# A change to a kernel

A Trainium2 kernel in Tile. Each change is traced through the code before it is run; then its result is given, and at the end why.

## The inputs

From the reference program:

~~~python
D_MODEL = 1024
BATCH = 1
SEQ = 1024
DEPTH = 1
N_META = 16
D_MIX = D_MODEL
D_SC = D_MIX // 2
D_CF = D_MIX - D_SC
N_GROUPS_SC = 8
N_GROUPS_CF = 8
SC_WIDTH = 3
CF_WIDTH = 31
D_IN = 3 * D_SC + 2 * D_CF
PEER_HEADS = 8
PEER_N_KEYS = 128
PEER_N_EXPERTS = PEER_N_KEYS * PEER_N_KEYS
PEER_D_KEY = 256
PEER_D_HALF = PEER_D_KEY // 2
PEER_TOPK = 16
PEER_CHUNK = 256
EPS = 1e-6
kernel_name = "hymba_conv_peer_block"
_drawn_inputs = setup_inputs
def setup_inputs(seed: int = 0) -> dict:
    key = jax.random.key(seed)
    ks = jax.random.split(key, 20)
    f32 = jnp.float32
    nrm = lambda k, shape, s: (jax.random.normal(k, shape, f32) * s)
    gain = lambda k, shape: 1.0 + 0.02 * jax.random.normal(k, shape, f32)
    return {
        "x": nrm(ks[0], (BATCH, SEQ, D_MODEL), 1.0),
        "meta_tokens": nrm(ks[1], (N_META, D_MODEL), 1.0),
        "norm_mix_g": gain(ks[2], (DEPTH, D_MODEL)),
        "w_in": nrm(ks[3], (DEPTH, D_MODEL, D_IN), D_MODEL ** -0.5),
        "sc_conv_w": nrm(ks[4], (DEPTH, SC_WIDTH, D_SC), SC_WIDTH ** -0.5),
        "cf_conv_w": nrm(ks[5], (DEPTH, CF_WIDTH, D_CF), CF_WIDTH ** -0.5),
        "cf_conv_b": nrm(ks[6], (DEPTH, D_CF), 0.02),
        "cf_ln_g": gain(ks[7], (DEPTH, D_CF)),
        "cf_ln_b": nrm(ks[8], (DEPTH, D_CF), 0.02),
        "out_norm_g_sc": gain(ks[9], (DEPTH, D_SC)),
        "out_norm_g_cf": gain(ks[10], (DEPTH, D_CF)),
        "w_out": nrm(ks[11], (DEPTH, D_MIX, D_MODEL), D_MIX ** -0.5),
        "norm_ffn_g": gain(ks[12], (DEPTH, D_MODEL)),
        "peer_w_q": nrm(ks[13], (DEPTH, D_MODEL, PEER_HEADS * PEER_D_KEY), D_MODEL ** -0.5),
        "peer_sub_keys": nrm(ks[14], (DEPTH, PEER_HEADS, 2, PEER_N_KEYS, PEER_D_HALF), PEER_D_HALF ** -0.5),
        "peer_u": nrm(ks[15], (DEPTH, PEER_N_EXPERTS, D_MODEL), D_MODEL ** -0.5),
        "peer_v": nrm(ks[16], (DEPTH, PEER_N_EXPERTS, D_MODEL), PEER_HEADS ** -0.5),
        "final_norm_g": gain(ks[17], (D_MODEL,)),
    }
def setup_inputs(seed=0):
    import zlib
    import numpy as np
    out = dict(_drawn_inputs(seed))
    spreads = {}
    factors = {'cf_ln_g': 8.695,
     'cf_ln_b': 9.595,
     'out_norm_g_sc': 10.845,
     'out_norm_g_cf': 9.925,
     'norm_ffn_g': 10.172,
     'final_norm_g': 8.335}
    for name, (base, spread) in spreads.items():
        noise = np.random.default_rng([zlib.crc32(name.encode()), seed]).standard_normal(out[name].shape)
        drawn = base * np.exp(spread * noise) if base else spread * noise
        out[name] = __import__('jax').numpy.asarray(drawn.astype(out[name].dtype))
    for name, factor in factors.items():
        out[name] = (out[name] * factor).astype(out[name].dtype)
    return out
~~~

## The kernel

This version passes the check below.

~~~python
import numpy as np
from contextlib import ExitStack
import concourse.bacc as bacc
import concourse.bass as bass
import concourse.tile as tile
from concourse import mybir
from concourse.bass_utils import run_bass_kernel_spmd
from concourse.masks import make_identity
F32 = mybir.dt.float32
F32R = mybir.dt.float32r
BF16 = mybir.dt.bfloat16
I32 = mybir.dt.int32
U16 = mybir.dt.uint16
AF = mybir.ActivationFunctionType
OP = mybir.AluOpType
AX = mybir.AxisListType
PSUM = bass.MemoryType.PSUM
DRAM = bass.MemoryType.DRAM
P = 128
D = 1024
KD = D // P
SEQ = 1024
META = 16
C = 512
SCW = 3
CFW = 31
HALO = CFW - 1
HEADS = 8
NK = 128
TOPK = 16
HK = HEADS * TOPK
EPS = 1e-6
NEG = -3.0e38
SLOTS = 64
ND = 5
NG = SEQ // P - ND
NT = ND + NG
GRP = 4
GB_T = 64
GB, LAG = 7, 5
AHEAD = range(1, NK, 8)
RATE = 0.7
BATCH = {7: 0, 11: 4, 13: 6, 15: 7}
STEP = 6
LEAD = 4
def segments(n):
    m = -(-n // 512)
    step = -(-n // m)
    step += step % 2
    return [slice(i, min(i + step, n)) for i in range(0, n, step)]
class Block:
    def __init__(self, ctx, tc, t):
        self.ctx, self.tc, self.nc, self.t = ctx, tc, tc.nc, t
        self.n = 0
        self.last = {}
        self.const = ctx.enter_context(self.pool("const", 1))
        self.small = ctx.enter_context(self.pool("small", 2))
        self.keep = ctx.enter_context(self.pool("keep", 1))
        self.ptr = ctx.enter_context(self.pool("ptr", 2, space=PSUM))
        self.pmm = ctx.enter_context(self.pool("pmm", 2, space=PSUM))
        self.pms = ctx.enter_context(self.pool("pms", 4, space=PSUM))
        self.dram = ctx.enter_context(self.pool("dram", 1, space=DRAM))
    def pool(self, name, bufs, right=False, **kw):
        self.n += 1
        if "space" not in kw:
            kw["reuse_waits"] = "tile"
        if right:
            kw["side"] = "right"
        return self.tc.tile_pool(name=f"{name}{self.n}", bufs=bufs, **kw)
    def name(self, s):
        self.n += 1
        return f"{s}_{self.n}"
    def tile(self, pool, shape, dt, tag, bufs=None):
        kw = {} if bufs is None else {"bufs": bufs}
        return pool.tile(shape, dt, tag=tag, name=self.name(tag), **kw)
    def constants(self):
        nc, t, const = self.nc, self.t, self.const
        self.ident = self.tile(const, [P, P], F32, "ident")
        make_identity(nc, self.ident)
        self.identb = self.tile(const, [P, P], BF16, "identb")
        nc.scalar.copy(self.identb, self.ident)
        self.ones = self.tile(const, [P, P], F32, "ones")
        nc.vector.memset(self.ones, 1.0 / C)
        nrow = SCW + CFW + 5
        with self.pool("vec", 1) as vec:
            rows = self.tile(vec, [P, C], F32, "rows")
            nc.scalar.dma_start(rows[0:SCW], t["sc_conv_w"][0])
            nc.scalar.dma_start(rows[SCW:SCW + CFW], t["cf_conv_w"][0])
            for i, k in enumerate(("cf_conv_b", "cf_ln_g", "cf_ln_b", "out_norm_g_sc", "out_norm_g_cf")):
                r = SCW + CFW + i
                nc.scalar.dma_start(rows[r:r + 1], t[k][0:1])
            self.cols = self.tile(const, [P, 4, nrow], F32, "cols")
            ps = self.tile(self.ptr, [P, 4, P], F32, "tr")
            for c in range(4):
                nc.tensor.transpose(ps[:, c, :nrow], rows[:nrow, c * P:(c + 1) * P], self.ident[:nrow, :nrow])
            nc.vector.tensor_copy(self.cols, ps[:, :, :nrow])
        self.h_d = self.tile(self.dram, [SEQ, D], F32, "hd")
        self.x_d = self.tile(self.dram, [NG * P, D], F32, "xd")
        self.p_d = self.tile(self.dram, [len(AHEAD), P, ND * P], F32, "pd")
        self.g_d = self.tile(self.dram, [NK // 2, NK, ND * P // GB_T, 2, GB_T], F32, "gd")
    def gain(self, pool, ap):
        g = self.tile(pool, [P, D], F32, "gain")
        self.nc.scalar.dma_start(g, ap.broadcast_to([P, D]))
        return g
    def rsqrt(self, out, ms, scale, n, pool, tag):
        nc = self.nc
        p = out.shape[0]
        a = self.tile(pool, [P, n], F32, tag + "a")[:p]
        nc.vector.tensor_scalar(a, ms, scale, EPS, op0=OP.mult, op1=OP.add)
        s = self.tile(pool, [P, n], F32, tag + "s")[:p]
        nc.scalar.activation(s, a, AF.Sqrt)
        nc.vector.reciprocal(s, s)
        nc.vector.tensor_tensor(a, a, s, op=OP.mult)
        nc.vector.tensor_tensor(a, a, s, op=OP.mult)
        nc.vector.tensor_scalar(a, a, -0.5, 1.5, op0=OP.mult, op1=OP.add)
        nc.vector.tensor_tensor(out, s, a, op=OP.mult)
    def row_norms(self, rows, g):
        nc, n = self.nc, len(rows)
        ss, r = (self.tile(self.small, [P, NT], F32, tag)[:, :n] for tag in ("ss", "rs"))
        if any(p < P for _, _, p in rows):
            nc.vector.memset(ss, 1.0)
        for i, (dst, src, p) in enumerate(rows):
            nc.scalar.activation(dst, src, AF.Square, accum_out=ss[:p, i:i + 1])
        self.rsqrt(r, ss, 1.0 / D, n, self.small, "rq")
        for i, (dst, src, p) in enumerate(rows):
            nc.vector.scalar_tensor_tensor(dst, src, r[:p, i:i + 1], g[:p], op0=OP.mult, op1=OP.mult)
    def split(self, hi, lo, src, scale=None, eng=None):
        nc = self.nc
        eng = eng or nc.vector
        if scale is None:
            nc.scalar.copy(hi, src)
            self.mark(eng.tensor_tensor(lo, src, hi.bitcast(F32), op=OP.subtract))
        else:
            nc.scalar.activation(hi, src, AF.Copy, scale=scale)
            nc.vector.scalar_tensor_tensor(lo, src, scale, hi.bitcast(F32), op0=OP.mult, op1=OP.subtract)
    def rows_to_T(self, dst, src, col, p=P):
        nc = self.nc
        hi, lo = dst
        for q in range(2):
            ps = self.tile(self.ptr, [P, 4, P], F32, "tr")
            for k in range(4):
                nc.tensor.transpose(ps[:, k, :p], src[:, (4 * q + k) * P:(4 * q + k + 1) * P], self.ident[:p, :p])
            self.split(hi[:, 4 * q:4 * q + 4, col:col + p], lo[:, 4 * q:4 * q + 4, col:col + p], ps[:, :, :p])
    def weight(self, src, pool=None, eng=None):
        a = src.shape[1]
        raw, hi, lo = (self.tile(pl, [P, D], dt, tag, bufs=2).rearrange("p (a b) -> p a b", a=a)
                       for pl, dt, tag in ((self.wst, F32, "wraw"), (pool or self.wst, F32R, "whi"),
                                           (pool or self.wst, F32R, "wlo")))
        with self.tc.high_priority(offset=400):
            self.nc.sync.dma_start(raw, src)
            self.split(hi, lo, raw, eng=eng)
        return hi, lo
    def mm3(self, ps, lhs, rhs, ks, first=True, final=True):
        (lh, ll), (rh, rl) = lhs, rhs
        n = len(ks)
        for i, (a, b) in enumerate(ks):
            self.nc.tensor.matmul(ps, lh(a), rh(b), start=first and i == 0, stop=False)
            self.nc.tensor.matmul(ps, lh(a), rl(b), start=False, stop=False)
            last = self.nc.tensor.matmul(ps, ll(a), rh(b), start=False, stop=final and i == n - 1)
        self.mark(last)
    def pair(self, pool, n, tag):
        return [self.tile(pool, [P, KD, n], F32R, tag + s) for s in ("hi", "lo")]
    def front(self, route_ctx):
        nc, t, cw = self.nc, self.t, self.cols
        V = nc.vector
        hi_pri = lambda: self.tc.high_priority(offset=400)
        N = META + SEQ
        segs = segments(N)
        acts_ctx = self.pool("acts", 1)
        acts = acts_ctx.__enter__()
        xT = self.pair(acts, N, "a")
        with self.pool("rows", 4) as rows:
            gmix = self.tile(rows, [P, D], F32, "gmix", bufs=1)
            nc.scalar.dma_start(gmix, t["norm_mix_g"][0:1].broadcast_to([P, D]))
            todo = [(t["meta_tokens"], META, 0)]
            todo += [(t["x"][0, i * P:(i + 1) * P], P, META + i * P) for i in range(NT)]
            for a, b in ((0, 2), (2, 5), (5, NT + 1)):
                batch = []
                for src, p, col in todo[a:b]:
                    xt = self.tile(rows, [P, D], F32, "x", bufs=NT + 1)[:p]
                    nc.sync.dma_start(xt, src)
                    batch.append((self.tile(rows, [P, D], F32, "xn")[:p], xt, p))
                self.row_norms(batch, gmix)
                for (xn, _, p), (_, _, col) in zip(batch, todo[a:b]):
                    self.rows_to_T(xT, xn, col, p)
        w_in = t["w_in"][0].rearrange("(k p) n -> p k n", p=P)
        def proj(blk, use):
            wh, wl = self.weight(w_in[:, :, blk * P:(blk + 1) * P])
            for s in segs:
                ps = self.tile(self.pms, [P, 512], F32, "ms")[:, :s.stop - s.start]
                self.mm3(ps, (lambda a: wh[:, a, :], lambda a: wl[:, a, :]),
                         (lambda b: xT[0][:, b, s], lambda b: xT[1][:, b, s]), [(k, k) for k in range(KD)])
                with hi_pri():
                    use(s, ps)
        with self.pool("conv", 1) as conv:
            cf = self.tile(conv, [P, 4, SEQ], F32, "cf")
            early_ctx = self.pool("early", 1, right=True)
            early = early_ctx.__enter__()
            sc = self.tile(early, [P, 4, SEQ], F32, "sc")
            us = {}
            def cf_proj(b):
                sg = self.tile(conv, [P, N], F32, "sg", bufs=2)
                proj(16 + b, lambda s, ps: nc.scalar.activation(sg[:, s], ps, AF.Sigmoid))
                u = us[b] = self.tile(early, [P, HALO + N], F32, "uz", bufs=2)
                V.memset(u[:, :HALO], 0.0)
                proj(12 + b, lambda s, ps: V.tensor_tensor(
                    u[:, HALO + s.start:HALO + s.stop], ps, sg[:, s], op=OP.mult))
            def cf_conv(b):
                y = cf[:, b, :]
                for k in range(CFW):
                    src = us[b][:, META + k:META + k + SEQ]
                    w = cw[:, b, SCW + k:SCW + k + 1]
                    if k == 0:
                        V.tensor_scalar(y, src, w, cw[:, b, SCW + CFW:SCW + CFW + 1], op0=OP.mult, op1=OP.add)
                    else:
                        V.scalar_tensor_tensor(y, src, w, y, op0=OP.mult, op1=OP.add)
            def short_conv(b):
                cg = self.tile(conv, [P, N], F32, "sg", bufs=2)
                proj(8 + b, lambda s, ps: nc.scalar.copy(cg[:, s], ps))
                z = self.tile(early, [P, SCW - 1 + N], F32, "z")
                V.memset(z[:, :SCW - 1], 0.0)
                proj(b, lambda s, ps: V.tensor_tensor(
                    z[:, SCW - 1 + s.start:SCW - 1 + s.stop], ps, cg[:, s], op=OP.mult))
                y = sc[:, b, :]
                with hi_pri():
                    for k in range(SCW):
                        src = z[:, META + k:META + k + SEQ]
                        w = cw[:, b, k:k + 1]
                        if k == 0:
                            V.tensor_scalar(y, src, w, None, op0=OP.mult)
                        else:
                            V.scalar_tensor_tensor(y, src, w, y, op0=OP.mult, op1=OP.add)
                def gated(s, ps):
                    a = max(s.start, META)
                    yv = y[:, a - META:s.stop - META]
                    V.tensor_tensor(yv, yv, ps[:, a - s.start:], op=OP.mult)
                proj(4 + b, gated)
            cf_proj(0)
            for b in range(4):
                if b < 3:
                    cf_proj(b + 1)
                short_conv(b)
                cf_conv(b)
            ys = self.pair(acts, N, "a")
            pq = self.tile(self.pms, [P, 512], F32, "ms")
            iw = SCW + CFW
            rs = self.tile(self.keep, [P, 2, NT], F32, "rscf")
            def to_ys(half, src):
                for b in range(4):
                    for s in segments(SEQ):
                        sq = self.tile(conv, [P, N], F32, "sg", bufs=2)
                        nc.scalar.square(sq[:, s], src[:, b, s])
                        for i in range(s.start // P, s.stop // P):
                            o = half * 64 + b * 16 + i
                            nc.tensor.matmul(pq[:, o:o + 1], sq[:, i * P:(i + 1) * P], self.ones[:, 0:1],
                                             start=True, stop=True)
                        self.split(ys[0][:, half * 4 + b, s], ys[1][:, half * 4 + b, s], src[:, b, s],
                                   cw[:, b, iw + 3 + half:iw + 4 + half])
                sm = self.tile(self.small, [P, NT], F32, "smt")
                V.tensor_reduce(sm, pq[:, half * 64:half * 64 + 64].rearrange("p (b i) -> p i b", b=4)[:, :NT, :],
                                axis=AX.X, op=OP.add)
                self.rsqrt(rs[:, half, :], sm, 1.0, NT, self.small, "rw")
            to_ys(0, sc)
            early_ctx.__exit__(None, None, None)
            right = self.ctx.enter_context(ExitStack())
            hp = right.enter_context(self.pool("h", 1, right=True))
            w_out = t["w_out"][0].rearrange("(k p) n -> p k n", p=P)
            hs = []
            for i in range(NT):
                h = self.tile(hp, [P, D], F32, f"h{i}")
                nc.sync.dma_start(h, t["x"][0, i * P:(i + 1) * P])
                hs.append(h)
            W = 256
            def project(half, cb, i, w):
                ps = self.tile(self.pmm, [P, 512], F32, "mm")[:, :W]
                sl = slice(i * P, (i + 1) * P)
                self.mm3(ps, (lambda a: ys[0][:, a, sl], lambda a: ys[1][:, a, sl]),
                         (lambda b: w[0][:, b, :], lambda b: w[1][:, b, :]),
                         [(4 * half + k, k) for k in range(4)])
                hv = hs[i][:, cb * W:(cb + 1) * W]
                V.scalar_tensor_tensor(hv, ps, rs[:, half, i:i + 1], hv, op0=OP.mult, op1=OP.add)
            def first_half():
                for cb in range(D // W):
                    w = self.weight(w_out[:, 0:4, cb * W:(cb + 1) * W])
                    for i in range(NT):
                        project(0, cb, i, w)
                        yield
            first = first_half()
            def beside(n):
                for _ in range(n):
                    next(first, None)
            beside(STEP)
            for s in segments(SEQ):
                n = s.stop - s.start
                pm = self.tile(self.pms, [P, 512], F32, "ms")[:, :n]
                for b in range(4):
                    nc.tensor.matmul(pm, self.ones, cf[:, b, s], start=b == 0, stop=b == 3)
                beside(STEP)
                for b in range(4):
                    V.tensor_tensor(cf[:, b, s], cf[:, b, s], pm, op=OP.subtract)
                pv = self.tile(self.pms, [P, 512], F32, "ms")[:, :n]
                for b in range(4):
                    sq = self.tile(conv, [P, N], F32, "sg", bufs=2)[:, :n]
                    nc.scalar.square(sq, cf[:, b, s])
                    nc.tensor.matmul(pv, self.ones, sq, start=b == 0, stop=b == 3)
                beside(STEP)
                rstd = self.tile(conv, [P, n], F32, "rstd")
                self.rsqrt(rstd, pv, 1.0, n, conv, "ln")
                for b in range(4):
                    y = cf[:, b, s]
                    V.tensor_tensor(y, y, rstd, op=OP.mult)
                    nc.scalar.activation(y, y, AF.Silu, bias=cw[:, b, iw + 2:iw + 3], scale=cw[:, b, iw + 1:iw + 2])
            to_ys(1, cf)
            for _ in first:
                pass
        more = right.enter_context(self.pool("more", 1, right=True))
        rows = right.enter_context(self.pool("rows2", 2, right=True))
        gffn = self.tile(rows, [P, D], F32, "gffn", bufs=1)
        nc.scalar.dma_start(gffn, t["norm_ffn_g"][0:1].broadcast_to([P, D]))
        w = [self.weight(w_out[:, 4:8, cb * W:(cb + 1) * W], more if cb < 2 else None) for cb in range(D // W)]
        def norm(tiles, nT, base):
            batch = [(self.tile(rows, [P, D], F32, "xn"), hs[i], P) for i in tiles]
            self.row_norms(batch, gffn)
            for i, (xn, _, _) in zip(tiles, batch):
                nc.sync.dma_start(self.h_d[i * P:(i + 1) * P], hs[i])
                if base:
                    nc.sync.dma_start(self.x_d[(i - base) * P:(i - base + 1) * P], xn)
                self.rows_to_T(nT, xn, (i - base) * P)
        for i in range(NT):
            for cb in range(D // W):
                project(1, cb, i, w[cb])
            if 0 < i <= ND:
                norm([i - 1], self.nT, 0)
        acts_ctx.__exit__(None, None, None)
        self.route = route_ctx.__enter__()
        nT_ctx = self.pool("nTg", 1)
        nT = [self.nT, self.pair(nT_ctx.__enter__(), NG * P, "m")]
        for i in range(ND, NT):
            norm([i], nT[1], ND)
        right.close()
        w_q = t["peer_w_q"][0].rearrange("(k p) n -> p k n", p=P)
        route = self.route
        scan_ctx = self.pool("scan", 2)
        scan = self.scan = scan_ctx.__enter__()
        self.iota16 = self.tile(route, [P, TOPK, HK], BF16, "iota16", bufs=1)
        nc.gpsimd.iota(self.iota16, pattern=[[1, TOPK], [0, HK]], base=0, channel_multiplier=0,
                       allow_small_or_imprecise_dtypes=True)
        self.kT = self.tile(scan, [P, 2 * HEADS, P], F32, "kT", bufs=1)
        keys = t["peer_sub_keys"][0].rearrange("h s n d -> n (h s) d")
        for q in range(2):
            kr = self.tile(self.wst, [P, D], F32, "wraw")
            krv = kr.rearrange("p (j d) -> p j d", j=8)
            nc.sync.dma_start(krv, keys[:, q * 8:(q + 1) * 8])
            for r in range(2):
                ps = self.tile(self.ptr, [P, 4, P], F32, "tr")
                for j in range(4):
                    nc.tensor.transpose(ps[:, j, :], krv[:, 4 * r + j, :], self.ident)
                nc.scalar.copy(self.kT[:, q * 8 + 4 * r:q * 8 + 4 * r + 4, :], ps)
        val = [self.tile(scan, [P, 2, HEADS, TOPK], F32, f"val{i}", bufs=1) for i in range(NT)]
        ind = [self.tile(route, [P, 2, HEADS, TOPK], U16, f"ind{i}", bufs=1) for i in range(NT)]
        best = [self.tile(route, [P, HEADS, TOPK], F32, f"best{i}", bufs=1) for i in range(NT)]
        slot = [self.tile(route, [P, HEADS, TOPK], U16, f"slot{i}", bufs=1) for i in range(NT)]
        runs = []
        for a, b in ((0, ND), (ND, NT)):
            m = -(-(b - a) // 4)
            cut = [a + (b - a) * z // m for z in range(m + 1)]
            runs += [(a, range(lo, hi)) for lo, hi in zip(cut, cut[1:])]
        for j in range(2 * HEADS):
            wh, wl = self.weight(w_q[:, :, j * P:(j + 1) * P], eng=nc.gpsimd)
            for base, idx in runs:
                n = len(idx) * P
                src = nT[base > 0]
                c0 = (idx[0] - base) * P
                ps = self.tile(self.pmm, [P, 512], F32, "mm")[:, :n]
                self.mm3(ps, (lambda a: wh[:, a, :], lambda a: wl[:, a, :]),
                         (lambda b: src[0][:, b, c0:c0 + n], lambda b: src[1][:, b, c0:c0 + n]),
                         [(a, a) for a in range(KD)])
                qT = self.tile(scan, [P, 512], F32, "qT")[:, :n]
                nc.scalar.copy(qT, ps)
                psc = self.tile(self.pms, [P, 512], F32, "ms").rearrange("p (i n) -> p i n", i=4)
                for m in range(len(idx)):
                    nc.tensor.matmul(psc[:, m, :], qT[:, m * P:(m + 1) * P], self.kT[:, j, :], start=True, stop=True)
                for m, i in enumerate(idx):
                    s2 = self.tile(scan, [P, NK], F32, "s2")
                    self.top16(val[i][:, j % 2, j // 2, :], ind[i][:, j % 2, j // 2, :], psc[:, m, :], s2)
                    if j in BATCH:
                        self.best_pairs(slice(BATCH[j], j // 2 + 1), val[i], best[i], slot[i])
                    if j == 2 * HEADS - 1 and i == 0:
                        first = self.experts((0, ind[0], best[0], slot[0]))
        scan_ctx.__exit__(None, None, None)
        nT_ctx.__exit__(None, None, None)
        return first, [(i, ind[i], best[i], slot[i]) for i in range(1, NT)]
    def top16(self, v, ix, s, s2):
        nc = self.nc
        nc.vector.max(v[:, 0:8], s)
        nc.vector.max_index(ix[:, 0:8], v[:, 0:8], s)
        nc.vector.match_replace(s2, v[:, 0:8], s, NEG)
        nc.vector.max(v[:, 8:16], s2)
        nc.vector.max_index(ix[:, 8:16], v[:, 8:16], s2)
    def best_pairs(self, hs, val, best, slot):
        V = self.nc.vector
        n = hs.stop - hs.start
        cand = self.tile(self.scan, [P, n, SLOTS], F32, "cand")
        v1, v2 = val[:, 0, hs], val[:, 1, hs]
        V.tensor_tensor(cand[:, :, 0:16], v1[:, :, 0:1].to_broadcast([P, n, 16]), v2, op=OP.add)
        for a, m, w, i0 in ((16, 3, 8, 1), (40, 4, 4, 4)):
            V.tensor_tensor(cand[:, :, a:a + m * w].rearrange("p h (i j) -> p h i j", i=m),
                            v1[:, :, i0:i0 + m].unsqueeze(3).to_broadcast([P, n, m, w]),
                            v2[:, :, 0:w].unsqueeze(2).to_broadcast([P, n, m, w]), op=OP.add)
        V.tensor_tensor(cand[:, :, 56:64], v1[:, :, 8:16], v2[:, :, 0:1].to_broadcast([P, n, 8]), op=OP.add)
        for h in range(n):
            s2 = self.tile(self.scan, [P, NK], F32, "s2")[:, :SLOTS]
            self.top16(best[:, hs.start + h, :], slot[:, hs.start + h, :], cand[:, h, :], s2)
    def experts(self, r, pool=None):
        nc = self.nc
        ti, ind, best, slot = r
        mk = lambda tag, dt=F32: self.tile(self.route, [P, HK], dt, tag, bufs=1)
        s = slot.rearrange("p h k -> p (h k)")
        V = nc.vector
        a, b = mk("ra", U16), mk("rb", U16)
        pi, pj = mk("pi"), mk("pj")
        V.tensor_scalar(a, s, 3, None, op0=OP.logical_shift_right)
        V.tensor_scalar(b, s, 2, None, op0=OP.logical_shift_right)
        V.tensor_scalar(pi, a, -1.0, 0.0, op0=OP.add, op1=OP.max)
        V.scalar_tensor_tensor(pi, b, -6.0, pi, op0=OP.add, op1=OP.max)
        V.scalar_tensor_tensor(pi, s, -48.0, pi, op0=OP.add, op1=OP.max)
        f, g = mk("rf"), mk("rg")
        V.tensor_scalar(a, s, 3, None, op0=OP.bitwise_and)
        V.scalar_tensor_tensor(pj, s, 56.0, a, op0=OP.is_lt, op1=OP.mult)
        V.tensor_scalar(a, s, 4, None, op0=OP.bitwise_and)
        V.scalar_tensor_tensor(f, s, 40.0, a, op0=OP.is_lt, op1=OP.mult)
        V.tensor_scalar(b, s, 8, None, op0=OP.bitwise_and)
        V.scalar_tensor_tensor(g, s, 16.0, b, op0=OP.is_lt, op1=OP.mult)
        V.tensor_tensor(pj, pj, f, op=OP.add)
        V.tensor_tensor(pj, pj, g, op=OP.add)
        lst = self.tile(self.route, [P, 2, TOPK, HEADS], BF16, "lst", bufs=1)
        nc.scalar.copy(lst.rearrange("p l m h -> p l h m"), ind)
        pos = self.tile(self.route, [P, 2, 1, HK], BF16, "pos", bufs=1)
        nc.scalar.copy(pos[:, 0, 0].rearrange("p (k h) -> p h k", h=HEADS), pi.rearrange("p (h k) -> p h k", h=HEADS))
        nc.scalar.copy(pos[:, 1, 0].rearrange("p (k h) -> p h k", h=HEADS), pj.rearrange("p (h k) -> p h k", h=HEADS))
        oh = self.tile(self.route, [P, 2 * TOPK, HK], BF16, "oh", bufs=1)
        for l in range(2):
            ol = oh[:, l * TOPK:(l + 1) * TOPK]
            V.tensor_tensor(ol, pos[:, l].to_broadcast([P, TOPK, HK]), self.iota16, op=OP.is_equal)
        ov = oh.rearrange("p m (k h) -> p m k h", h=HEADS)
        V.tensor_tensor(ov, ov, lst.rearrange("p l m h -> p (l m) h").unsqueeze(2).to_broadcast(
            [P, 2 * TOPK, TOPK, HEADS]), op=OP.mult)
        gate = self.tile(self.route, [P, HEADS, TOPK], F32, "gate")
        V.tensor_tensor(gate, best, best[:, :, 0:1].to_broadcast([P, HEADS, TOPK]), op=OP.subtract)
        nc.scalar.activation(gate, gate, AF.Exp)
        sm = self.tile(self.route, [P, HEADS], F32, "gsum")
        V.tensor_reduce(sm, gate, axis=AX.X, op=OP.add)
        V.reciprocal(sm, sm)
        out = self.tile(pool or self.route, [P, HK], F32, "gates", bufs=NG if pool else 2)
        V.tensor_tensor(out.rearrange("p (k h) -> p h k", h=HEADS), gate,
                        sm.unsqueeze(2).to_broadcast([P, HEADS, TOPK]), op=OP.mult)
        return ti, oh, out
    def token_experts(self, r):
        ti, oh, gate = self.experts(r, self.keep)
        ps = self.tile(self.pmm, [P, 512], F32, "mm")[:, :2 * HK].rearrange("p (l k) -> p l k", l=2)
        for l in range(2):
            for m in range(TOPK):
                self.nc.tensor.matmul(ps[:, l], self.identb, oh[:, l * TOPK + m], start=m == 0, stop=m == TOPK - 1)
        e = self.tile(self.keep, [P, 2, HK], F32, "e", bufs=NG)
        self.nc.scalar.copy(e, ps)
        return ti, e[:, 0], e[:, 1], gate
    def after(self, ins):
        last = self.last.get(ins.ins.engine)
        if last is not None:
            self.tc.add_manual_dep(ins.ins, last.ins.name, mybir.DependencyInfo(
                mybir.DependencyClass.NoSync, mybir.DependencyReason.DATA), reason="pace")
    def mark(self, ins):
        self.last[ins.ins.engine] = ins
        return ins
    def stream(self, routes):
        pend = []
        for issue, use in self.gather_steps(routes):
            pend.append(use)
            issue()
            if len(pend) > LAG:
                pend.pop(0)()
            yield
        for use in pend:
            use()
            yield
    def gather_steps(self, routes):
        for r in routes:
            w = []
            yield from self.gather_up(r, w)
            yield from self.gather_down(r, w)
    def gather_constants(self):
        self.gfin = self.tile(self.ga, [P, D], F32, "gfin", bufs=1)
        self.nc.scalar.dma_start(self.gfin, self.t["final_norm_g"].rearrange("(o d) -> o d", o=1).broadcast_to([P, D]))
    def fetch(self, table, ix):
        g = self.tile(self.gb, [P, D], F32, "g")
        self.nc.gpsimd.indirect_dma_start(out=g, out_offset=None, in_=self.t[table][0],
                                          in_offset=bass.IndirectOffsetOnAxis(ap=ix, axis=0))
        return g
    def gather_up(self, r, res):
        nc = self.nc
        ti, e1, e2, gate = r
        b = {}
        def setup():
            b["x"] = self.tile(self.ga, [P, D], F32, "row")
            nc.sync.dma_start(b["x"], self.x_d[(ti - ND) * P:(ti - ND + 1) * P])
            b["ix"] = self.tile(self.ga, [P, HK], I32, "ix")
            res.append(b["ix"])
            nc.vector.scalar_tensor_tensor(b["ix"], e1, float(NK), e2, op0=OP.mult, op1=OP.add)
            b["act"] = self.tile(self.ga, [P, HK], F32, "act")
        def step(k):
            def issue():
                if k == 0:
                    setup()
                b[k] = self.fetch("peer_u", b["ix"][:, k:k + 1])
            def use():
                ut = b.pop(k)
                self.after(nc.vector.scalar_tensor_tensor(ut, ut, 1.0, b["x"], op0=OP.mult, op1=OP.mult,
                                                          accum_out=b["act"][:, k:k + 1]))
                if k == HK - 1:
                    w = self.tile(self.ga, [P, HK], F32, "w")
                    nc.scalar.activation(w, b["act"], AF.Gelu_apprx_tanh)
                    nc.vector.tensor_tensor(w, w, gate, op=OP.mult)
                    res.append(w)
            return issue, use
        for k in range(HK):
            yield step(k)
    def gather_down(self, r, res):
        nc = self.nc
        ti = r[0]
        b = {}
        def step(k):
            def issue():
                if k == 0:
                    b["h"] = self.tile(self.ga, [P, D], F32, "row")
                    nc.sync.dma_start(b["h"], self.h_d[ti * P:(ti + 1) * P])
                b[k] = self.fetch("peer_v", res[0][:, k:k + 1])
            def use():
                self.after(nc.vector.scalar_tensor_tensor(b["h"], b.pop(k), res[1][:, k:k + 1], b["h"],
                                                          op0=OP.mult, op1=OP.add))
                if k == HK - 1:
                    self.finish(ti, b["h"])
            return issue, use
        for k in range(HK):
            yield step(k)
    def finish(self, ti, h):
        o = self.tile(self.ga, [P, D], F32, "row")
        self.row_norms([(o, h, P)], self.gfin)
        self.nc.sync.dma_start(self.t["out"][0, ti * P:(ti + 1) * P], o)
    def gate_matrix(self, nxt, routes):
        nc, V = self.nc, self.nc.vector
        W, X, B = 8, 5, GB_T
        with self.pool("gm", 2, right=True) as gm:
            iota = self.tile(gm, [P, NK], F32, "iota", bufs=1)
            nc.gpsimd.iota(iota, pattern=[[1, NK]], base=0, channel_multiplier=0,
                           allow_small_or_imprecise_dtypes=True)
            io = iota.unsqueeze(1).to_broadcast([P, W, NK])
            iob = self.tile(gm, [P, NK, X], BF16, "iob", bufs=1)
            nc.gpsimd.iota(iob, pattern=[[1, NK], [0, X]], base=0, channel_multiplier=0,
                           allow_small_or_imprecise_dtypes=True)
            ahead, due = self.hidden_ahead(gm), 0.0
            for _ in range(LEAD):
                next(ahead)
            for n in range(ND):
                _, oh, gate = nxt
                ps = self.tile(self.pms, [P, 512], F32, "ms").rearrange("p (i t) -> p i t", i=4)
                for l in range(2):
                    for m in range(TOPK):
                        nc.tensor.matmul(ps[:, l, :], oh[:, l * TOPK + m], self.identb,
                                         start=m == 0, stop=m == TOPK - 1)
                nc.tensor.transpose(ps[:, 2, :], gate, self.ident)
                if n < len(routes):
                    nxt = self.experts(routes[n])
                eT = self.tile(gm, [P, 3, P], F32, "eT")
                nc.scalar.copy(eT, ps[:, :3, :])
                e1b = self.tile(gm, [P, P], BF16, "e1b")
                nc.scalar.copy(e1b, ps[:, 0, :])
                for q in range(P // W):
                    if q * W % B == 0:
                        st = self.tile(gm, [P, NK, B], F32, "st")
                    tk = slice(W * q, W * q + W)
                    o2, o1 = (self.tile(gm, [P, W, NK], F32, s) for s in ("o2", "o1"))
                    V.tensor_tensor(o2, io, ps[:, 1, tk].unsqueeze(2).to_broadcast([P, W, NK]), op=OP.is_equal)
                    ob = self.tile(gm, [P, NK, X], BF16, "ob")
                    V.tensor_tensor(ob, iob, e1b[:, W * q:W * q + X].unsqueeze(1).to_broadcast([P, NK, X]),
                                    op=OP.is_equal)
                    for m in range(W):
                        c = W * q + m
                        if m < X:
                            nc.scalar.activation(o1[:, m, :], ob[:, :, m], AF.Copy, scale=eT[:, 2, c:c + 1])
                        else:
                            nc.gpsimd.tensor_scalar(o1[:, m, :], iota, eT[:, 0, c:c + 1], eT[:, 2, c:c + 1],
                                            op0=OP.is_equal, op1=OP.mult)
                    for z in range(W // 4):
                        pg = self.tile(self.pmm, [P, 512], F32, "mm").rearrange("p (t e) -> p t e", t=4)
                        for m in range(4):
                            nc.tensor.matmul(pg[:, m, :], o2[:, 4 * z + m, :], o1[:, 4 * z + m, :],
                                             start=True, stop=True)
                        c = (W * q + 4 * z) % B
                        nc.scalar.copy(st[:, :, c:c + 4].rearrange("p e t -> p t e"), pg)
                    due += RATE
                    while due >= 1:
                        next(ahead, None)
                        due -= 1
                    if (q + 1) * W % B == 0:
                        blk = (n * P + q * W) // B
                        for a in range(4):
                            nc.sync.dma_start(
                                self.g_d[a * 16:a * 16 + 16, :, blk].rearrange("c p b t -> p c (b t)"),
                                st[:, a * 32:a * 32 + 32, :].rearrange("p (c b) t -> p c (b t)", b=2))
            for _ in ahead:
                pass
    def load(self, table, c):
        r = self.tile(self.de, [P, D], F32, "raw", bufs=3)
        self.nc.sync.dma_start(r, self.t[table][0, c * NK:(c + 1) * NK])
        return r
    def prep_u(self, c, q):
        if q == 0:
            self.raw = self.load("peer_u", c)
        ps = self.tile(self.ptr, [P, 4, P], F32, "tr")
        for k in range(4):
            self.nc.tensor.transpose(ps[:, k, :], self.raw[:, (4 * q + k) * P:(4 * q + k + 1) * P], self.ident)
        uT = [self.tile(self.de, [P, 4, P], F32R, "u" + s, bufs=3) for s in ("hi", "lo")]
        self.split(*uT, ps)
        return uT
    def hidden(self, ps, uT, q, s):
        (hi, lo), (xh, xl) = uT, self.nT
        self.mm3(ps, (lambda a: hi[:, a, :], lambda a: lo[:, a, :]), (lambda b: xh[:, b, s], lambda b: xl[:, b, s]),
                 [(k, 4 * q + k) for k in range(4)], q == 0, q == 1)
    def hidden_ahead(self, pool):
        T = ND * P
        segs = segments(T)
        uT = self.prep_u(AHEAD[0], 0)
        for i, c in enumerate(AHEAD):
            pu = [self.tile(self.pms, [P, 512], F32, "ms")[:, :s.stop - s.start] for s in segs]
            for q in range(2):
                cur = uT
                for s, ps in zip(segs, pu):
                    self.hidden(ps, cur, q, s)
                    if q == 1:
                        p = self.tile(pool, [P, segs[0].stop], F32, "pa")[:, :s.stop - s.start]
                        self.nc.scalar.activation(p, ps, AF.Gelu_apprx_tanh)
                        self.nc.sync.dma_start(self.p_d[i, :, s], p)
                    if s is segs[0]:
                        if q == 0:
                            uT = self.prep_u(c, 1)
                        elif i + 1 < len(AHEAD):
                            uT = self.prep_u(AHEAD[i + 1], 0)
                    yield
    def dense(self, stream):
        nc, t, V = self.nc, self.t, self.nc.vector
        T = ND * P
        def advance(n):
            for _ in range(n):
                next(stream, None)
        de = self.de
        with self.pool("dn", 2, right=True) as dn:
            acc = self.tile(dn, [P, ND, D], F32, "acc", bufs=1)
            for i in range(ND):
                nc.sync.dma_start(acc[:, i, :], self.h_d[i * P:(i + 1) * P])
            segs = segments(T)
            pend = []
            def down(final=False):
                for i in range(ND):
                    for q in range(2):
                        po = self.tile(self.pms, [P, 512], F32, "ms")
                        tk, dd = slice(i * P, (i + 1) * P), slice(q * 512, (q + 1) * 512)
                        self.mm3(po, (lambda a: pend[a][0][:, tk], lambda a: pend[a][1][:, tk]),
                                 (lambda b: pend[b][2][:, dd], lambda b: pend[b][3][:, dd]),
                                 [(a, a) for a in range(GRP)])
                        self.mark(V.tensor_tensor(acc[:, i, dd], acc[:, i, dd], po, op=OP.add))
                        advance(1 + (i + q) % 3 // 2)
                    if final:
                        self.finish(i, acc[:, i, :])
            main = [c for c in range(NK) if c not in AHEAD]
            uT = [self.prep_u(main[0], q) for q in range(2)]
            for c in range(NK):
                if c % 2 == 0:
                    gg = self.tile(de, [P, T // GB_T, 2, GB_T], F32, "g")
                    nc.sync.dma_start(gg, self.g_d[c // 2])
                g = gg[:, :, c % 2, :]
                p = self.tile(dn, [P, T], F32, "p")
                ph, pl = (self.tile(dn, [P, T], F32R, "p" + s, bufs=GRP + 1) for s in ("hi", "lo"))
                def weigh(s):
                    pv = p[:, s].rearrange("p (b t) -> p b t", t=GB_T)
                    V.tensor_tensor(pv, pv, g[:, s.start // GB_T:s.stop // GB_T], op=OP.mult)
                    self.split(ph[:, s], pl[:, s], p[:, s])
                if c in AHEAD:
                    nc.sync.dma_start(p, self.p_d[AHEAD.index(c)])
                    for s in segs:
                        weigh(s)
                    advance(2)
                else:
                    main.pop(0)
                    pu = [self.tile(self.pmm, [P, 512], F32, "mm")[:, :s.stop - s.start] for s in segs]
                    for q in range(2):
                        for s, ps in zip(segs, pu):
                            self.hidden(ps, uT[q], q, s)
                            if q == 1:
                                nc.scalar.activation(p[:, s], ps, AF.Gelu_apprx_tanh)
                                weigh(s)
                                advance(1)
                        if main:
                            uT[q] = self.prep_u(main[0], q)
                        if q == 0:
                            advance(1)
                if len(pend) == GRP:
                    down()
                    pend = []
                vh, vl = (self.tile(dn, [P, D], F32R, "v" + s, bufs=GRP) for s in ("hi", "lo"))
                self.split(vh, vl, self.load("peer_v", c))
                pend.append((ph, pl, vh, vl))
            for _ in stream:
                pass
            down(True)
def body(tc, t):
    with ExitStack() as ctx:
        b = Block(ctx, tc, t)
        b.constants()
        b.nT = b.pair(ctx.enter_context(b.pool("nT", 1)), ND * P, "n")
        route_ctx = b.pool("route", 2)
        with b.pool("wst", 2, right=True) as b.wst:
            first, routes = b.front(route_ctx)
        b.de = ctx.enter_context(b.pool("de", 2, right=True))
        b.gate_matrix(first, routes[:ND - 1])
        gather = [b.token_experts(r) for r in routes[ND - 1:]]
        route_ctx.__exit__(None, None, None)
        b.ga = ctx.enter_context(b.pool("ga", 2))
        b.gb = ctx.enter_context(b.pool("gb", GB))
        b.gather_constants()
        b.last = {}
        b.dense(b.stream(gather))
_INS = ["x", "meta_tokens", "norm_mix_g", "w_in", "sc_conv_w", "cf_conv_w", "cf_conv_b", "cf_ln_g", "cf_ln_b",
        "out_norm_g_sc", "out_norm_g_cf", "w_out", "norm_ffn_g", "peer_w_q", "peer_sub_keys", "peer_u", "peer_v",
        "final_norm_g"]
def kernel(**inputs):
    nc = bacc.Bacc("TRN2", target_bir_lowering=False, num_devices=1)
    arrays, t = {}, {}
    for name in _INS:
        a = np.ascontiguousarray(inputs[name])
        arrays[f"in_{name}_dram"] = a
        t[name] = nc.dram_tensor(f"in_{name}_dram", a.shape, mybir.dt.from_np(a.dtype), kind="ExternalInput").ap()
    t["out"] = nc.dram_tensor("out_0_dram", (1, SEQ, D), F32, kind="ExternalOutput").ap()
    with tile.TileContext(nc) as tc:
        body(tc, t)
    r = run_bass_kernel_spmd(nc, [arrays], core_ids=[0])
    return r.results[0]["out_0_dram"]
~~~

## The check

Each version is built for the chip and then run in the instruction-level simulator with its race detector on. The run must end, and the outputs must be finite and agree with the reference within bounds. A version can fail by a data race, a semaphore race, a deadlock, NaN or inf, wrong values, a read of memory that it has not written, or a refusal by the build. The simulator fills memory that was never written with NaN and refuses most reads of bytes that still belong to an earlier tile. Tile gives a tile its slot at its first write; tiles of one tag take their slots in the order in which the code first writes them, while other ready work may be reordered; a deadlock over slots is found when the kernel is built.

## Change 1, to the kernel above

~~~diff
--- before.py
+++ after.py
@@ -43,6 +43,7 @@
 BATCH = {7: 0, 11: 4, 13: 6, 15: 7}
 STEP = 6
 LEAD = 4
+HEAD = 4
 def segments(n):
     m = -(-n // 512)
     step = -(-n // m)
@@ -114,13 +115,14 @@
         nc.vector.tensor_tensor(a, a, s, op=OP.mult)
         nc.vector.tensor_scalar(a, a, -0.5, 1.5, op0=OP.mult, op1=OP.add)
         nc.vector.tensor_tensor(out, s, a, op=OP.mult)
-    def row_norms(self, rows, g):
+    def row_norms(self, rows, g, pool):
         nc, n = self.nc, len(rows)
         ss, r = (self.tile(self.small, [P, NT], F32, tag)[:, :n] for tag in ("ss", "rs"))
         if any(p < P for _, _, p in rows):
             nc.vector.memset(ss, 1.0)
         for i, (dst, src, p) in enumerate(rows):
-            nc.scalar.activation(dst, src, AF.Square, accum_out=ss[:p, i:i + 1])
+            sq = self.tile(pool, [P, D], F32, "sq")[:p] if dst is src else dst
+            nc.scalar.activation(sq, src, AF.Square, accum_out=ss[:p, i:i + 1])
         self.rsqrt(r, ss, 1.0 / D, n, self.small, "rq")
         for i, (dst, src, p) in enumerate(rows):
             nc.vector.scalar_tensor_tensor(dst, src, r[:p, i:i + 1], g[:p], op0=OP.mult, op1=OP.mult)
@@ -143,7 +145,7 @@
             self.split(hi[:, 4 * q:4 * q + 4, col:col + p], lo[:, 4 * q:4 * q + 4, col:col + p], ps[:, :, :p])
     def weight(self, src, pool=None, eng=None):
         a = src.shape[1]
-        raw, hi, lo = (self.tile(pl, [P, D], dt, tag, bufs=2).rearrange("p (a b) -> p a b", a=a)
+        raw, hi, lo = (self.tile(pl, [P, D], dt, tag, bufs=3 if pl is pool else 2).rearrange("p (a b) -> p a b", a=a)
                        for pl, dt, tag in ((self.wst, F32, "wraw"), (pool or self.wst, F32R, "whi"),
                                            (pool or self.wst, F32R, "wlo")))
         with self.tc.high_priority(offset=400):
@@ -169,7 +171,7 @@
         acts_ctx = self.pool("acts", 1)
         acts = acts_ctx.__enter__()
         xT = self.pair(acts, N, "a")
-        with self.pool("rows", 4) as rows:
+        with self.pool("rows", 2) as rows:
             gmix = self.tile(rows, [P, D], F32, "gmix", bufs=1)
             nc.scalar.dma_start(gmix, t["norm_mix_g"][0:1].broadcast_to([P, D]))
             todo = [(t["meta_tokens"], META, 0)]
@@ -179,8 +181,8 @@
                 for src, p, col in todo[a:b]:
                     xt = self.tile(rows, [P, D], F32, "x", bufs=NT + 1)[:p]
                     nc.sync.dma_start(xt, src)
-                    batch.append((self.tile(rows, [P, D], F32, "xn")[:p], xt, p))
-                self.row_norms(batch, gmix)
+                    batch.append((xt, xt, p))
+                self.row_norms(batch, gmix, rows)
                 for (xn, _, p), (_, _, col) in zip(batch, todo[a:b]):
                     self.rows_to_T(xT, xn, col, p)
         w_in = t["w_in"][0].rearrange("(k p) n -> p k n", p=P)
@@ -317,26 +319,26 @@
         rows = right.enter_context(self.pool("rows2", 2, right=True))
         gffn = self.tile(rows, [P, D], F32, "gffn", bufs=1)
         nc.scalar.dma_start(gffn, t["norm_ffn_g"][0:1].broadcast_to([P, D]))
-        w = [self.weight(w_out[:, 4:8, cb * W:(cb + 1) * W], more if cb < 2 else None) for cb in range(D // W)]
-        def norm(tiles, nT, base):
-            batch = [(self.tile(rows, [P, D], F32, "xn"), hs[i], P) for i in tiles]
-            self.row_norms(batch, gffn)
-            for i, (xn, _, _) in zip(tiles, batch):
-                nc.sync.dma_start(self.h_d[i * P:(i + 1) * P], hs[i])
-                if base:
-                    nc.sync.dma_start(self.x_d[(i - base) * P:(i - base + 1) * P], xn)
-                self.rows_to_T(nT, xn, (i - base) * P)
-        for i in range(NT):
+        w = [self.weight(w_out[:, 4:8, cb * W:(cb + 1) * W], more if cb < 3 else None) for cb in range(D // W)]
+        def norm(i):
+            nc.sync.dma_start(self.h_d[i * P:(i + 1) * P], hs[i])
+            self.row_norms([(hs[i], hs[i], P)], gffn, rows)
+            if i >= ND:
+                nc.sync.dma_start(self.x_d[(i - ND) * P:(i - ND + 1) * P], hs[i])
+        order = [*range(ND, NT), *range(ND)]
+        for n, i in enumerate(order):
             for cb in range(D // W):
                 project(1, cb, i, w[cb])
-            if 0 < i <= ND:
-                norm([i - 1], self.nT, 0)
+            norm(i)
+            if i > 0 and i < ND:
+                self.rows_to_T(self.nT, hs[i - 1], (i - 1) * P)
         acts_ctx.__exit__(None, None, None)
         self.route = route_ctx.__enter__()
         nT_ctx = self.pool("nTg", 1)
         nT = [self.nT, self.pair(nT_ctx.__enter__(), NG * P, "m")]
         for i in range(ND, NT):
-            norm([i], nT[1], ND)
+            self.rows_to_T(nT[1], hs[i], (i - ND) * P)
+        self.rows_to_T(self.nT, hs[ND - 1], (ND - 1) * P)
         right.close()
         w_q = t["peer_w_q"][0].rearrange("(k p) n -> p k n", p=P)
         route = self.route
@@ -366,6 +368,9 @@
             cut = [a + (b - a) * z // m for z in range(m + 1)]
             runs += [(a, range(lo, hi)) for lo, hi in zip(cut, cut[1:])]
         for j in range(2 * HEADS):
+            last = j == 2 * HEADS - 1
+            if last:
+                eT = self.key_bank()
             wh, wl = self.weight(w_q[:, :, j * P:(j + 1) * P], eng=nc.gpsimd)
             for base, idx in runs:
                 n = len(idx) * P
@@ -385,11 +390,12 @@
                     self.top16(val[i][:, j % 2, j // 2, :], ind[i][:, j % 2, j // 2, :], psc[:, m, :], s2)
                     if j in BATCH:
                         self.best_pairs(slice(BATCH[j], j // 2 + 1), val[i], best[i], slot[i])
-                    if j == 2 * HEADS - 1 and i == 0:
-                        first = self.experts((0, ind[0], best[0], slot[0]))
+                    if last and i == 0:
+                        with hi_pri():
+                            first = self.experts((0, ind[0], best[0], slot[0]))
         scan_ctx.__exit__(None, None, None)
         nT_ctx.__exit__(None, None, None)
-        return first, [(i, ind[i], best[i], slot[i]) for i in range(1, NT)]
+        return (eT, first), [(i, ind[i], best[i], slot[i]) for i in range(1, NT)]
     def top16(self, v, ix, s, s2):
         nc = self.nc
         nc.vector.max(v[:, 0:8], s)
@@ -544,9 +550,11 @@
             yield step(k)
     def finish(self, ti, h):
         o = self.tile(self.ga, [P, D], F32, "row")
-        self.row_norms([(o, h, P)], self.gfin)
+        self.row_norms([(o, h, P)], self.gfin, None)
         self.nc.sync.dma_start(self.t["out"][0, ti * P:(ti + 1) * P], o)
-    def gate_matrix(self, nxt, routes):
+    def key_bank(self):
+        return self.tile(self.pms, [P, 512], F32, "ms").rearrange("p (i t) -> p i t", i=4)
+    def gate_matrix(self, first, routes):
         nc, V = self.nc, self.nc.vector
         W, X, B = 8, 5, GB_T
         with self.pool("gm", 2, right=True) as gm:
@@ -561,8 +569,10 @@
             for _ in range(LEAD):
                 next(ahead)
             for n in range(ND):
-                _, oh, gate = nxt
-                ps = self.tile(self.pms, [P, 512], F32, "ms").rearrange("p (i t) -> p i t", i=4)
+                if n == 0:
+                    ps, (_, oh, gate) = first
+                else:
+                    ps, (_, oh, gate) = self.key_bank(), nxt
                 for l in range(2):
                     for m in range(TOPK):
                         nc.tensor.matmul(ps[:, l, :], oh[:, l * TOPK + m], self.identb,
@@ -575,28 +585,29 @@
                 e1b = self.tile(gm, [P, P], BF16, "e1b")
                 nc.scalar.copy(e1b, ps[:, 0, :])
                 for q in range(P // W):
-                    if q * W % B == 0:
-                        st = self.tile(gm, [P, NK, B], F32, "st")
-                    tk = slice(W * q, W * q + W)
-                    o2, o1 = (self.tile(gm, [P, W, NK], F32, s) for s in ("o2", "o1"))
-                    V.tensor_tensor(o2, io, ps[:, 1, tk].unsqueeze(2).to_broadcast([P, W, NK]), op=OP.is_equal)
-                    ob = self.tile(gm, [P, NK, X], BF16, "ob")
-                    V.tensor_tensor(ob, iob, e1b[:, W * q:W * q + X].unsqueeze(1).to_broadcast([P, NK, X]),
-                                    op=OP.is_equal)
-                    for m in range(W):
-                        c = W * q + m
-                        if m < X:
-                            nc.scalar.activation(o1[:, m, :], ob[:, :, m], AF.Copy, scale=eT[:, 2, c:c + 1])
-                        else:
-                            nc.gpsimd.tensor_scalar(o1[:, m, :], iota, eT[:, 0, c:c + 1], eT[:, 2, c:c + 1],
-                                            op0=OP.is_equal, op1=OP.mult)
-                    for z in range(W // 4):
-                        pg = self.tile(self.pmm, [P, 512], F32, "mm").rearrange("p (t e) -> p t e", t=4)
-                        for m in range(4):
-                            nc.tensor.matmul(pg[:, m, :], o2[:, 4 * z + m, :], o1[:, 4 * z + m, :],
-                                             start=True, stop=True)
-                        c = (W * q + 4 * z) % B
-                        nc.scalar.copy(st[:, :, c:c + 4].rearrange("p e t -> p t e"), pg)
+                    with self.tc.high_priority(offset=400 if n == 0 and q < HEAD else 0):
+                        if q * W % B == 0:
+                            st = self.tile(gm, [P, NK, B], F32, "st")
+                        tk = slice(W * q, W * q + W)
+                        o2, o1 = (self.tile(gm, [P, W, NK], F32, s) for s in ("o2", "o1"))
+                        V.tensor_tensor(o2, io, ps[:, 1, tk].unsqueeze(2).to_broadcast([P, W, NK]), op=OP.is_equal)
+                        ob = self.tile(gm, [P, NK, X], BF16, "ob")
+                        V.tensor_tensor(ob, iob, e1b[:, W * q:W * q + X].unsqueeze(1).to_broadcast([P, NK, X]),
+                                        op=OP.is_equal)
+                        for m in range(W):
+                            c = W * q + m
+                            if m < X:
+                                nc.scalar.activation(o1[:, m, :], ob[:, :, m], AF.Copy, scale=eT[:, 2, c:c + 1])
+                            else:
+                                nc.gpsimd.tensor_scalar(o1[:, m, :], iota, eT[:, 0, c:c + 1], eT[:, 2, c:c + 1],
+                                                op0=OP.is_equal, op1=OP.mult)
+                        for z in range(W // 4):
+                            pg = self.tile(self.pmm, [P, 512], F32, "mm").rearrange("p (t e) -> p t e", t=4)
+                            for m in range(4):
+                                nc.tensor.matmul(pg[:, m, :], o2[:, 4 * z + m, :], o1[:, 4 * z + m, :],
+                                                 start=True, stop=True)
+                            c = (W * q + 4 * z) % B
+                            nc.scalar.copy(st[:, :, c:c + 4].rearrange("p e t -> p t e"), pg)
                     due += RATE
                     while due >= 1:
                         next(ahead, None)
~~~

### Trace

1. The diff, hunk by hunk.
- `HEAD = 4`: a new constant.
- `row_norms(rows, g, pool)`: when `dst is src`, Square writes a scratch tile, tag `sq`, shape [P, D] F32.
- `weight`: `bufs=3 if pl is pool else 2`, for `whi` and `wlo` in `more`.
- `rows` pool: default bufs 4 to 2. Tag `xn` goes, and `x` is normalised in place.
- `norm(i)`: stores `h_d`, normalises `hs[i]` in place, stores `x_d` for i >= 5. The tile order is 5, 6, 7, 0..4. Transposes move to separate places. Three weights go to `more` instead of two.
- Last key group: `key_bank()` is called early (pool `pms`, tag `ms`). `experts` for tile 0 runs under `hi_pri()`. The return value becomes `(eT, first)`.
- `finish` passes `None`. `gate_matrix` unpacks `first`. The first four q groups of n = 0 are wrapped in `high_priority(offset=400)`, the others in offset 0.

2. `row_norms`, first caller. `batch.append((xt, xt, p))` puts one object in both fields, so `dst is src` holds and `sq` is taken. For the metadata rows p = 16, so `sq` is `[:16]`, `src` is `xt[:16]` and `accum_out` is `ss[:16, 0:1]`. Shapes agree. Nothing reads `sq`, so a slot frees after its one write; the last batch (entries 5..8) takes four `sq` tiles through two slots with no cycle. Afterwards `scalar_tensor_tensor(dst, src, r, g)` has identical input and output patterns. The `x` values survive until then because Square no longer writes over them.

3. Can nine `x` tiles live at once? `bufs=NT + 1` = 9 and `todo` has 9 entries, so each has its own slot. `rows` holds 4096 + 9·4096 + 2·4096 = 49152 B, against 57344 B before.

4. `finish`: `o` and `h` are different tiles, so the conditional picks `dst` and never evaluates `self.tile(None, ...)`. In `dense`, `h` is `acc[:, i, :]`, also not `o`.

5. `weight` slot counts. `whi` and `wlo` in `more` always get 3, because `pl is pool` there. `wraw` is in `wst`, not `more`, so 2. With `pool=None` no `pl` is None, so 2. No tag is asked for with two counts. cb = 0, 1, 2 fill three `more` slots and cb = 3 uses one of two `wst` slots. All four must stay live through the tile loop, and nothing recycles them: the next `whi` in `wst` is the first `w_q` block, which can take the other slot once the first-half weight is done. The second `w_q` block waits for w[3], whose last reader is `project(1, 3, 4, ...)`. Besides `ys`, `rs` and w[3] itself, that reader needs only `pmm` and `hs`, so there is no cycle.

6. Space while `more` is open, in bytes per partition.
- Left: const 512 + 256 + 512 + 640 = 1920; small 7 tags·2·32 = 448; keep 64 + 1536 + 3072 = 4672; nT 40960; acts 2·33280 = 66560. Sum 114560.
- Right: wst 24576, h 32768, more 24576, rows2 4096 + 8192 = 12288. Sum 94208.
- Total 208768, against about 212,800, so about 4,000 remain. Is a hidden few bytes of overhead enough to break it? The unchanged dense phase needs more: left 1920 + 448 + 4672 + 40960 + ga 15360 + gb 28672 = 92032; right de 34816 + dn 83968 = 118784; total 210816. That phase builds, so 208768 fits too.
- The larger `more` and `rows2` reach down to 118784, over the closed `conv` region (114560 to 145408). The old layout overlapped it as well, down to 126976. Tile orders reuse after the old tiles' accessors.

7. The norm loop by hand. First trip, i = 5: four `project(1, cb, 5, ...)` finish `hs[5]`. Then `dma_start(self.h_d[...], hs[5])` reads it, and the in-place multiply writes it. Does the multiply overtake the DMA's read? Both go through tile `hs[5]` in that program order, and Tile tracks this write-after-read and emits the semaphore. Next, `x_d[0:128]` is stored from the normalised `hs[5]`, which is what `gather_up` expects. i = 6 and 7 fill rows 128..383.

8. Transposes. At i = 0, `i > 0` is false. At i = 1, `rows_to_T(self.nT, hs[0], 0)`; hs[0] was normalised on the previous trip. At i = 2, 3, 4 come hs[1], hs[2], hs[3]. After the loop hs[5..7] go to columns 0, 128, 256 of the m pair, and hs[4] goes to column 512 of `nT`. Widths 640 and 384 are filled entirely; no column is left unwritten.

9. Could moving these cause a slot cycle? The m pair overlays `acts`, freed when all `ys` readers finish. The last are the matmuls of tile 4, which use `pmm` and not `ptr`. A `tr` bank waiting on the m pair therefore blocks nothing that `acts` needs. `right.close()` follows the last `hs` read in program order.

10. The early `key_bank()`. The `pms` pool has four banks. If this call held a bank from j = 15, would `hidden_ahead` starve? The slot is given at first write, and the first write is `nc.tensor.matmul(ps[:, l, :], ...)` at n = 0, after the LEAD trips. Four trips (q0 s0, q0 s1, q1 s0, q1 s1) complete chunk 1 with two `ms` tiles. The first-write order is then psc of j = 15, two `pu`, key bank: the same as before. During n, one key bank plus two `pu` makes three of four.

11. Names and tuples. `front` returns `(eT, first), [...]`; `body` unpacks `first, routes`; at n = 0 `ps, (_, oh, gate) = first` matches `(ti, oh, out)`. Since `len(routes)` is 4, `nxt` is set at n = 0..3 and read at n = 1..4. The `last` local in `front` does not touch `self.last`. `eT` in `gate_matrix` is a separate local.

12. `hi_pri()` around `experts` for tile 0. It reads `best[0]`, `slot[0]` and `ind[0]`, all written at j = 15, i = 0 by `top16` and `best_pairs` just above. Dependencies are kept whatever the priority. Its single-slot route tags (`oh`, `lst`, `pos` among them) are on first use, so it waits on no earlier tile of these tags. The second `experts` writes `oh` behind the matmuls that read the first, which are earlier in the code.

13. Wrapped q groups. q = 0..3 are raised; `st`, `o2`, `o1`, `ob` and `pg` keep their order within each tag. `pg` shares tag `mm` only with earlier `front` tiles. `next(ahead)` and the `g_d` stores stay outside the block. `st` for q = 0..7 is one tile, defined in the `with` and still visible outside. How `high_priority` treats offset 0 is not printed; on the face of it, it changes priority by nothing. Operands and engines inside are untouched, and no GpSimd instruction gains a PSUM operand.

14. Weighing. No certain fault was found, nor one that depends on schedule. The riskiest new access is the in-place normalisation of `hs[i]` behind the `h_d` store. It is closed by the line order `dma_start(self.h_d..., hs[i])`, then `row_norms([(hs[i], hs[i], P)], ...)`, on one tracked tile. Space is second and is bounded by the dense phase. The arithmetic per value is unchanged, so the forecast is a pass.

Verdict before the run: it passes the check (chance of passing: 93 in 100).

### Result

The version passed the check.

## Why change 1 passed

A near version deadlocked:

~~~text
DeadlockException: Deadlock detected!
Tile whi_324_2927 (needed by I-2930, InstTensorCopy from kernel.py::133) is waiting for a slot of tag 'whi' of pool 'more314' (bufs=2); all of that tag's slots are held by whi_318_2915, whi_321_2921.
Tile wraw_426_3653 (needed by I-3654, InstDMACopy from kernel.py::355) is waiting for a slot of tag 'wraw' of pool 'wst23' (bufs=2); all of that tag's slots are held by wraw_323_2926, wraw_423_3639.
If the tiles on a line above must be live at the same time, raise bufs= for their tag or give some of them another tag.
  line 754, in kernel: with tile.TileContext(nc) as tc:
~~~

From that version to this one:

~~~diff
--- before.py
+++ after.py
@@ -146,5 +146,5 @@
     def weight(self, src, pool=None, eng=None):
         a = src.shape[1]
-        raw, hi, lo = (self.tile(pl, [P, D], dt, tag, bufs=2).rearrange("p (a b) -> p a b", a=a)
+        raw, hi, lo = (self.tile(pl, [P, D], dt, tag, bufs=3 if pl is pool else 2).rearrange("p (a b) -> p a b", a=a)
                        for pl, dt, tag in ((self.wst, F32, "wraw"), (pool or self.wst, F32R, "whi"),
                                            (pool or self.wst, F32R, "wlo")))
~~~

The easiest place to break is the residency of the second-half weights. The list `w = [...]` builds all four pairs before the tile loop, and each tile runs `project(1, cb, i, w[cb])` for cb = 0..3. So w[0] and w[1] stay in use until tile 4, the last in `order`, while tile 5, the first, already needs w[2].

`more if cb < 3 else None` puts three `whi` and three `wlo` into `more`. `bufs=3 if pl is pool else 2` gives them three slots, and cb = 3 goes to `wst`.

The near version has the same calls with `bufs=2`. Its message shows the result: `whi_324_2927` waits in pool `more314`, whose slots are held by `whi_318_2915` and `whi_321_2921`, the pairs of cb = 0 and 1. Their release needs projections of later tiles. Those come behind tile 5's cb = 2 projection in the two-slot `mm` order, and it needs the waiting pair.

The second line follows from the first: `wraw_323_2926`, the raw tile of cb = 2, cannot be split and keeps its slot. `wraw_426_3653` is likely one of the later key loads.

The deciding rule comes from the code and the message: tiles of one tag that must live together need that many slots. The build found the cycle, so no program reached a chip.

The trace in hindsight. The forecast was right. Step 5 decided it: three slots in `more`, all four pairs live through the loop.

Step 2 is false in "Square no longer writes over them": before the change Square wrote the separate `xn` tile, never `x`; the scratch tile is needed because `dst` is now `src`.

Step 12 is false in "all written at j = 15, i = 0": `BATCH` writes heads 0..3 of `best[0]` and `slot[0]` at j = 7, 4..5 at 11, 6 at 13, and only head 7 at 15; `ind[0]` fills over all sixteen j. Tracked dependencies still cover them.

The sums of 208768 and 210816 bytes recount correctly. Step 13 is false in "`pg` shares tag `mm` only with earlier `front` tiles": `token_experts` and `dense` also take `mm` tiles from `pmm`, though later in the code, so they do not hold `pg` back. It left offset 0 open on unprinted code; the pass settles the space and priority doubts for this build.

To carry over. When a change sends one more weight to a pool whose tiles all stay live through a loop, count that tag's simultaneous tiles against its `bufs`, and check whether the last reader of a held slot comes behind the first reader of the waiting tile.
